# A change to a kernel

A Trainium2 kernel in raw Bass. Each change is traced through the code before it is run; then its result is given, and at the end why.

## The inputs

From the reference program:

~~~python
D_MODEL = 1024
BATCH = 1
SEQ = 1024
DEPTH = 1
DEC_BATCH = 8
DEC_SEQ = 16
PAST_LEN = 512
CHUNK = 64
N_META = 16
HEAD_DIM = 64
FOX_HEADS = 8
SWA_HEADS = 8
SWA_KV_HEADS = 2
WINDOW = 128
WINDOW_CHUNKS = WINDOW // CHUNK
SWA_BUF = min(WINDOW, PAST_LEN)
D_FF = 4 * D_MODEL
ROPE_THETA = 10000.0
Q_BLOCK = 128
EPS = 1e-6
FORGET_BIAS_INIT = 3.0
FOX_W = FOX_HEADS * HEAD_DIM
SWA_QW = SWA_HEADS * HEAD_DIM
SWA_KVW = SWA_KV_HEADS * HEAD_DIM
IN_SIZES = (FOX_W, FOX_W, FOX_W, FOX_HEADS, SWA_QW, SWA_KVW, SWA_KVW, D_MODEL, D_MODEL)
D_IN = sum(IN_SIZES)
kernel_name = "fox_swa_sink_meta_streaming_encoder_step"
_drawn_inputs = setup_inputs
def setup_inputs(seed: int = 0) -> dict:
    key = jax.random.key(seed)
    ks = jax.random.split(key, 20)
    nrm = lambda k, shape, scale: jax.random.normal(k, shape, jnp.float32) * scale
    return {
        'x_prompt': nrm(ks[0], (BATCH, SEQ, D_MODEL), 1.0),
        'x_sample': nrm(ks[1], (DEC_BATCH, DEC_SEQ, D_MODEL), 1.0),
        'cache_fox_k': nrm(ks[2], (DEPTH, DEC_BATCH, PAST_LEN, FOX_HEADS, HEAD_DIM), 1.0),
        'cache_fox_v': nrm(ks[3], (DEPTH, DEC_BATCH, PAST_LEN, FOX_HEADS, HEAD_DIM), 1.0),
        'cache_fox_logf': jax.nn.log_sigmoid(FORGET_BIAS_INIT + nrm(ks[4], (DEPTH, DEC_BATCH, PAST_LEN, FOX_HEADS), 1.0)),
        'cache_swa_k': nrm(ks[5], (DEPTH, DEC_BATCH, SWA_BUF, SWA_KV_HEADS, HEAD_DIM), 1.0),
        'cache_swa_v': nrm(ks[6], (DEPTH, DEC_BATCH, SWA_BUF, SWA_KV_HEADS, HEAD_DIM), 1.0),
        'meta_tokens': nrm(ks[7], (N_META, D_MODEL), 1.0),
        'w_in': nrm(ks[8], (DEPTH, D_MODEL, D_IN), D_MODEL ** -0.5),
        'b_forget': FORGET_BIAS_INIT + nrm(ks[9], (DEPTH, FOX_HEADS), 0.1),
        'attn_sinks': nrm(ks[10], (DEPTH, SWA_HEADS), 0.5),
        'w_o_fox': nrm(ks[11], (DEPTH, FOX_W, D_MODEL), FOX_W ** -0.5),
        'w_o_swa': nrm(ks[12], (DEPTH, SWA_QW, D_MODEL), SWA_QW ** -0.5),
        'w_out': nrm(ks[13], (DEPTH, D_MODEL, D_MODEL), D_MODEL ** -0.5),
        'g_pre_mix': 1.0 + nrm(ks[14], (DEPTH, D_MODEL), 0.05),
        'g_post_mix': 1.0 + nrm(ks[15], (DEPTH, D_MODEL), 0.05),
        'g_pre_mlp': 1.0 + nrm(ks[16], (DEPTH, D_MODEL), 0.05),
        'g_post_mlp': 1.0 + nrm(ks[17], (DEPTH, D_MODEL), 0.05),
        'w_up': nrm(ks[18], (DEPTH, D_MODEL, D_FF), D_MODEL ** -0.5),
        'w_down': nrm(ks[19], (DEPTH, D_FF, D_MODEL), D_FF ** -0.5),
    }
def setup_inputs(seed=0):
    import zlib
    import numpy as np
    out = dict(_drawn_inputs(seed))
    spreads = {}
    factors = {'attn_sinks': 8.0}
    for name, (base, spread) in spreads.items():
        noise = np.random.default_rng([zlib.crc32(name.encode()), seed]).standard_normal(out[name].shape)
        drawn = base * np.exp(spread * noise) if base else spread * noise
        out[name] = __import__('jax').numpy.asarray(drawn.astype(out[name].dtype))
    for name, factor in factors.items():
        out[name] = (out[name] * factor).astype(out[name].dtype)
    return out
~~~

## The kernel

This version passes the check below. Parts that the changes do not touch are left out, as marked.

~~~python
from contextlib import ExitStack
import concourse.bass as bass
from concourse import mybir
P = 128
F32 = mybir.dt.float32
F32R = mybir.dt.float32r
ALU = mybir.AluOpType
ACT = mybir.ActivationFunctionType
AX_X = mybir.AxisListType.X
D = 1024
KT = D // P
META, SEQ, STREAMS, NEW = 16, 1024, 8, 16
PAST, SBUF_WIN = 512, 128
SAMPLE = STREAMS * NEW
TOK = SEQ + SAMPLE
# ... lines 16 to 20 left out
DFF = 4 * D
# ... lines 22 to 31 left out
TT = TOK // P
GRP = 4
NGRP = DFF // (GRP * P)
# ... lines 35 to 57 left out
    def __init__(self, b, per=0, it=0):
        self.n = b + per * it if per else b
        self.slot = b % 2
        self.nth = b // 2 + (per // 2) * it if per else b // 2
def layer(nc, I, O, scratch):
    o_scr, sig_scr, h_scr = scratch
    keep = ExitStack()
    with keep:
        def sb(name, shape, dt=F32, ctx=keep):
            return ctx.enter_context(nc.sbuf_tensor(name, shape, dt))
        def sem(name):
            return keep.enter_context(nc.semaphore(name))
        gb = [keep.enter_context(nc.psum_tensor(f"gb{c}", [P, 512], F32)) for c in range(3)]
        sc = [keep.enter_context(nc.psum_tensor(f"sc{c}", [P, 512], F32)) for c in range(2)]
        tp = [keep.enter_context(nc.psum_tensor(f"tp{c}", [P, 512], F32)) for c in range(2)]
        po = keep.enter_context(nc.psum_tensor("po", [P, 512], F32))
        dn = [sc[0], sc[1], tp[0], tp[1]]
        hb = [po, gb[2]]
        raw = [sb(f"raw{s}", [P, 1024]) for s in range(2)]
# ... lines 77 to 151 left out
        Oh = sb("Oh", [P, KT * TOK], F32R, B1)
        Ol = sb("Ol", [P, KT * TOK], F32R, B1)
# ... lines 154 to 171 left out
        yacc = sb("yacc", [P, TT * D], ctx=B3)
# ... lines 173 to 177 left out
        hend = sb("hend", [P, TT * D], ctx=E1)
        gend = sb("gend", [P, D], ctx=E1)
        jend = sb("jend", [P, D], ctx=E1)
        E1.close()
        Xh3 = Xh[:, :].rearrange("p (k n) -> p k n", k=KT)
        Xl3 = Xl[:, :].rearrange("p (k n) -> p k n", k=KT)
        Mh3 = Mh[:, :].rearrange("p (k n) -> p k n", k=KT)
        Ml3 = Ml[:, :].rearrange("p (k n) -> p k n", k=KT)
        Oh3 = Oh[:, :].rearrange("p (k n) -> p k n", k=KT)
        Ol3 = Ol[:, :].rearrange("p (k n) -> p k n", k=KT)
        raw_full = [sem(f"raw_full{s}") for s in range(2)]
        w_hi, w_lo = sem("w_hi"), sem("w_lo")
        gemm_done = sem("gemm_done")
        bank_free = [sem(f"bank_free{c}") for c in range(3)]
        tp_full = sem("tp_full")
        tp_free = [sem(f"tp_free{s}") for s in range(2)]
        sc_full, sc_free = sem("sc_full"), sem("sc_free")
        cst_in, cst_r = sem("cst_in"), sem("cst_r")
        x_in = [sem(f"x_in{t}") for t in range(10)]
# ... lines 197 to 203 stand in the diff
        es_done, tot_done = sem("es_done"), sem("tot_done")
        gate_1, sig_done, sig_out = sem("gate_1"), sem("sig_done"), sem("sig_out")
        rope_sh, rope_a, rope_b = sem("rope_sh"), sem("rope_a"), sem("rope_b")
        vb_done, kb_out = sem("vb_done"), sem("kb_out")
        swa_cur, q_moved, qk_moved = sem("swa_cur"), sem("q_moved"), sem("qk_moved")
        c_in = [sem(f"c_in{e}") for e in range(2)]
        sam_free, s_stage, s_cs, s_red = sem("sam_free"), sem("s_stage"), sem("s_cs"), sem("s_red")
        s_exp, s_sum, s_scl = sem("s_exp"), sem("s_sum"), sem("s_scl")
        sg_in = [sem(f"sg_in{e}") for e in range(2)]
        o_hi, o_lo, m_sum, m_hi, m_lo = sem("o_hi"), sem("o_lo"), sem("m_sum"), sem("m_hi"), sem("m_lo")
        wo_hi, wo_lo = sem("wo_hi"), [sem(f"wo_lo{e}") for e in range(2)]
        g2_in, g3_in, rv_done = sem("g2_in"), sem("g3_in"), sem("rv_done")
        xr_in = [sem(f"xr_in{e}") for e in range(2)]
        dn_full, dn_free = sem("dn_full"), sem("dn_free")
        hT_full, hT_free, h_hi = sem("hT_full"), [sem(f"hT_free{e}") for e in range(2)], sem("h_hi")
        h_done, hn_done, sq_a, sq_b = sem("h_done"), sem("hn_done"), sem("sq_a"), sem("sq_b")
        h_out = [sem(f"h_out{e}") for e in range(2)]
        u_hi, u_sq, u_lo, d_hi, d_lo = sem("u_hi"), sem("u_sq"), sem("u_lo"), sem("d_hi"), sem("d_lo")
        yn_done, y_done, y_out = sem("yn_done"), [sem(f"y_done{e}") for e in range(2)], sem("y_out")
        def cols_of(w, c0, reg=None, step=0):
            v = w.rearrange("(k p) n -> p k n", p=P)
            cs_ = bass.ds(reg * step + c0, P) if step else slice(c0, c0 + P)
            return [(lambda d: d[:, 0:4, :], v[:, 0:4, cs_]), (lambda d: d[:, 4:8, :], v[:, 4:8, cs_])]
        def cols_qb(reg):
            v = I["w_in"].rearrange("(k p) n -> p k n", p=P)
            return [(lambda d, g=g: d[:, :, g * DH:(g + 1) * DH],
                     v[:, :, bass.ds(reg * DH + (COL_QB + g * 4 * DH), DH)]) for g in range(2)]
        def cols_gate(g0, reg=None, step=0):
            return cols_of(I["w_in"], COL_GA + g0 * P, reg, step * P)
        def load(sp, U, parts):
            if not isinstance(U.n, int) or U.n >= 2:
                sp.wait_ge(w_lo, U.n - 1)
            dst = raw[U.slot][:, :].rearrange("p (k n) -> p k n", k=KT)
            for part, src in parts:
                sp.dma_start(part(dst), src).then_inc(raw_full[U.slot], 16)
        def hi(act, U, used=None):
            act.wait_ge(raw_full[U.slot], U.nth * 32 + 32)
            if not isinstance(U.n, int) or U.n >= 2:
                act.wait_ge(gemm_done, U.n * 3 - 3 if used is None else used)
            nc.scalar.activation(wh[U.slot][:, :], raw[U.slot][:, :], ACT.Copy).then_inc(w_hi, 1)
        def lo(pool, U):
            pool.wait_ge(w_hi, U.n + 1)
            nc.gpsimd.tensor_tensor(wl[U.slot][:, :], raw[U.slot][:, :], wh[U.slot][:, :].bitcast(F32),
                                    ALU.subtract).then_inc(w_lo, 1)
        def gemm(pe, U, c, cols, between=()):
            if c == 0:
                pe.wait_ge(w_lo, U.n + 1)
# ... lines 251 to 260 left out
            last.then_inc(gemm_done, 1)
# ... lines 262 to 267 left out
        def gemm_wait(eng, U, c):
            eng.wait_ge(gemm_done, U.n * 3 + (c + 1))
        def four(bank):
            return bank[:, :].rearrange("p (j n) -> p j n", j=4)
        XROWS = [META] + [P] * 9
# ... lines 273 to 275 left out
        def norm_sp(sp):
            sp.dma_start(ident[:, :], I["cst"][:, C_ID:C_ID + P]).then_inc(cst_in, 16)
            sp.dma_start(cst[:, :], I["cst"]).then_inc(cst_in, 16)
            for t in range(10):
                sp.dma_start(xt[t][0:XROWS[t], :], XSRC[t]).then_inc(x_in[t], 16)
                if t == 1:
                    load(sp, Unit(0), cols_of(I["w_in"], COL_F))
                    sp.dma_start(gpre[:, :], I["g_pre_mix"].to_broadcast([P, D])).then_inc(g_in, 16)
                    load(sp, Unit(1), cols_of(I["w_in"], COL_QA))
            sp.wait_ge(x_chain, 1)
            sp.dma_start(sinkb, I["attn_sinks"].to_broadcast([P, HEADS])).then_inc(g_in, 16)
            sp.dma_start(bf, I["b_forget"].rearrange("o h -> h o")).then_inc(g_in, 16)
            for h in range(HEADS):
                row = (h % 4) * 32 + (h // 4) * 16
                sp.dma_start(sinkrow[row:row + 16, :], I["attn_sinks"][:, h:h + 1].to_broadcast([16, 1])).then_inc(g_in, 16)
        def norm_act(act):
            act.wait_ge(x_chain, 1)
            for t in range(10):
                act.wait_ge(x_in[t], 16)
                if t:
                    act.wait_ge(ssq_done, t)
                nc.scalar.activation(junk[0:XROWS[t], :], xt[t][0:XROWS[t], :], ACT.Square,
                                     accum_out=ssq[0:XROWS[t], t:t + 1]).then_inc(ssq_done, 1)
            act.wait_ge(rstd_done, 1)
            nc.scalar.activation(rstd[:, 0:10], rv[:, 0:10], ACT.Sqrt).then_inc(sq_done, 1)
# ... lines 301 to 308 left out
        def rsqrt_dve(v, n, base, y0_ready, y0_count):
# ... lines 310 to 312 left out
            nc.vector.tensor_tensor(t1, y, y, ALU.mult).then_inc(x_chain, 1)
            v.wait_ge(x_chain, base + 1)
            nc.vector.tensor_tensor(t2, t1, w, ALU.mult).then_inc(x_chain, 1)
            v.wait_ge(x_chain, base + 2)
            nc.vector.tensor_scalar(t1, t2, -0.5, 1.5, ALU.mult, ALU.add).then_inc(x_chain, 1)
            v.wait_ge(x_chain, base + 3)
            nc.vector.tensor_tensor(y, y, t1, ALU.mult).then_inc(x_chain, 1)
            v.wait_ge(x_chain, base + 4)
        def norm_dve(v):
# ... lines 322 to 326 left out
            nc.vector.tensor_scalar(var[:, 0:10], ssq[:, 0:10], 1.0 / D, EPS, ALU.mult, ALU.add).then_inc(x_chain, 1)
# ... lines 328 to 331 left out
            for t in range(11):
                if t < 10:
                    n = XROWS[t]
                    nc.vector.scalar_tensor_tensor(xt[t][0:n, :], xt[t][0:n, :], rstd[0:n, t:t + 1], gpre[0:n, :],
                                                   ALU.mult, ALU.mult).then_inc(xs_done, 1)
# ... lines 337 to 373 left out
        def round_fill(pe, R, blocks, n=P, m=P):
# ... lines 375 to 391 left out
        def lf_dve_z(v, c):
            a, b = CHUNK_ALL[c]
            gemm_wait(v, Unit(U_F), c)
            nc.vector.tensor_scalar(lz[:, a:b], gb[c][0:8, 0:b - a], bf, None, ALU.add).then_inc(bank_free[c], 1)
# ... lines 396 to 453 left out
        def gate_store(sp, g):
            sp.wait_ge(sig_done, g * 3 + 3)
            dst = sig_scr[g * P:g * P + P, :] if isinstance(g, int) else sig_scr[bass.ds(g * P, P), :]
# ... lines 457 to 677 left out
        def fox_turn_kv(pe, S, j):
            src, U = (nC, S.own[2]) if j < 3 else (nB, S.own[1])
# ... lines 680 to 691 left out
        def fox_setup_act(act, S):
# ... lines 693 to 697 left out
            for j in range(6):
                R = A_.round(j)
                dst = vcur if j < 3 else ktm
# ... lines 701 to 795 left out
        def fox_step_sp(sp, S, qb=None):
# ... lines 797 to 810 left out
        def swa_pre_pe(pe):
# ... lines 812 to 814 left out
            src = [ktm[:, c:c + P] for c in vcols] + [kbT[:, S0 - P:S0], kbT[:, S0:S0 + P]]
# ... lines 816 to 903 left out
        def swa_step_sp(sp, S, after=None):
# ... lines 905 to 1036 left out
        def sam_rest_act(act, S, following):
            for j, dst, src in ((4, KwT[:, :], slice(0, P)), (6, vn[:, 0:512], slice(0, NEW))):
                R = S.round(j)
                act.wait_ge(tp_full, R.n + 1)
                nc.scalar.activation(dst, tp[R.slot][src, 0:dst.shape[1]], ACT.Copy).then_inc(tp_free[R.slot], 1)
            gate_act(act, S.U, 1, S.b + 8)
            act.wait_ge(s_red, S.b * 5 + 5)
            nc.scalar.activation(Ps[:, 0:512], sc[0][:, :], ACT.Exp, bias=nms[:, 0:1], accum_out=sms[:, 0:1]).then_inc(sc_free, 1)
            nc.scalar.activation(Ps[:, 512:528], sc[1][:, 0:NEW], ACT.Exp, bias=nms[:, 0:1], accum_out=sms[:, 1:2]).then_inc(s_exp, 1)
            nc.scalar.activation(Pw[:, 0:160], sc[1][:, 32:192], ACT.Exp, bias=nms[:, 1:2], accum_out=sms[:, 2:3]).then_inc(sc_free, 1)
# ... lines 1047 to 1054 left out
        def sam_rest_dve(v, S, following):
            R = S.round(5)
            v.wait_ge(tp_full, R.n + 1)
            nc.vector.tensor_tensor_scan(cs[:, 0:512], one8[:, :], tp[R.slot][0:8, :], 0.0,
                                         ALU.mult, ALU.add).then_inc(tp_free[R.slot], 1)
# ... lines 1060 to 1062 left out
            nc.vector.tensor_tensor_scan(cs[:, 512:528], one8[:, 0:NEW], lf16[:, :], cs[:, 511:512],
                                         ALU.mult, ALU.add).then_inc(s_cs, 1)
# ... lines 1065 to 1074 left out
            nc.vector.tensor_scalar(nms[:, 1:2], mxs[:, 2:3], sinkrow, -1.0, ALU.max, ALU.mult).then_inc(s_red, 1)
            v.wait_ge(sc_free, S.chunk(1).n + 1)
            v.wait_ge(s_exp, S.b * 2 + 2)
            nc.vector.tensor_tensor(tots[:, 0:1], sms[:, 0:1], sms[:, 1:2], ALU.add).then_inc(s_sum, 1)
            nc.vector.tensor_tensor(tots[:, 1:2], sms[:, 2:3], sms[:, 3:4], ALU.add).then_inc(s_sum, 1)
# ... lines 1080 to 1082 left out
            nc.vector.tensor_scalar(Ps[:, 0:528], Ps[:, 0:528], invs[:, 0:1], None, ALU.mult).then_inc(s_scl, 1)
            nc.vector.tensor_scalar(Pw[:, 0:160], Pw[:, 0:160], invs[:, 1:2], None, ALU.mult).then_inc(s_scl, 1)
# ... lines 1085 to 1111 left out
        MIX_G = 3 * U_MIX
# ... lines 1113 to 1120 left out
        def enter_mix(eng):
            eng.wait_ge(gemm_done, MIX_G)
            eng.wait_ge(o_done, OREADY)
            eng.wait_ge(sig_out, 16 * 16)
        def mix_load(sp, f):
            if f >= 3:
                sp.wait_ge(tp_full, MIX_RB + 2 * (f - 2))
            sp.dma_start(ot[f % 3][:, :], o_scr[P * f:P * f + P, :]).then_inc(x_in[f], 16)
        def sg_load(sp, s, f, reg=None):
            for dst, base in ((sga, 0), (sgb, D)):
                rows = slice(base + f * P, base + f * P + P) if reg is None else bass.ds(reg * (2 * P) + (base + f * P), P)
                sp.dma_start(dst[s][:, :], sig_scr[rows, :]).then_inc(sg_in[s], 16)
        def split_o_pe(pe, t):
            pe.wait_ge(x_in[t], 32)
            for h in range(2):
                round_fill(pe, Count(MIX_RB + 2 * t + h), [ot[t % 3][:, P * (4 * h + j):P * (4 * h + j) + P] for j in range(4)])
        def split_act(act, t, H3, rb, banks, sem_full, sem_hi, n0):
            for h in range(2):
                act.wait_ge(sem_full, rb + 2 * t + h + 1)
                nc.scalar.activation(H3[:, 4 * h:4 * h + 4, P * t:P * t + P], four(banks[h]), ACT.Copy).then_inc(sem_hi, 1)
        def split_dve(v, t, H3, L3, banks, sem_hi, free):
            for h in range(2):
                v.wait_ge(sem_hi, 2 * t + h + 1)
                nc.vector.tensor_tensor(L3[:, 4 * h:4 * h + 4, P * t:P * t + P], four(banks[h]),
                                        H3[:, 4 * h:4 * h + 4, P * t:P * t + P].bitcast(F32), ALU.subtract).then_inc(free[h], 1)
# ... lines 1146 to 1151 left out
        def mix_pe(pe, M, y, c):
            if y == 0 and c == 0:
                pe.wait_ge(w_lo, M.U.n + 1)
# ... lines 1155 to 1164 left out
            last.then_inc(gemm_done, 1)
        def mix_dve(v, M, y, c):
# ... lines 1167 to 1169 left out
            v.wait_ge(gemm_done, M.g + (3 * y + c + 1))
            nc.vector.tensor_tensor(s_, gb[c][:, 0:384], s_, ALU.mult).then_inc(bank_free[c], 1)
# ... lines 1172 to 1178 left out
        def mix_pool(pool, M, c):
            pool.wait_ge(bank_free[c], M.used + 2)
            s_ = sga[M.s][:, 384 * c:384 * c + 384]
            nc.gpsimd.tensor_tensor(s_, s_, sgb[M.s][:, 384 * c:384 * c + 384], ALU.add).then_inc(m_sum, 1)
# ... lines 1183 to 1197 left out
        OUT_G = MIX_G + 48
        xrows = [I["x_prompt"][0, P * t:P * t + P, :] for t in range(8)] + [XSRC[9]]
# ... lines 1200 to 1203 left out
        def out_sp(sp):
            for k in range(8):
                U = Unit(U_OUT + k)
                if k < 2:
                    sp.wait_ge(w_lo, U.n - 1)
                else:
                    sp.wait_ge(wo_lo[k % 2], k // 2)
                dst = raw[U.slot][:, :].rearrange("p (k n) -> p k n", k=KT)
                for part_, src in row_parts(I["w_out"][P * k:P * k + P, :]):
                    sp.dma_start(part_(dst), src).then_inc(raw_full[U.slot], 16)
            sp.wait_ge(gemm_done, OUT_G)
            sp.wait_ge(m_lo, 24)
            sp.dma_start(gpost[:, :], I["g_post_mix"].to_broadcast([P, D])).then_inc(g2_in, 16)
            sp.dma_start(gmlp[:, :], I["g_pre_mlp"].to_broadcast([P, D])).then_inc(g2_in, 16)
            for t in range(TT + 2):
                if t < TT:
# ... lines 1220 to 1225 stand in the diff
        def out_hi(act, k):
            U = Unit(U_OUT + k)
            act.wait_ge(raw_full[U.slot], U.nth * 32 + 32)
            act.wait_ge(gemm_done, OUT_G)
            nc.scalar.activation(woh[:, D * k:D * k + D], raw[U.slot][:, :], ACT.Copy).then_inc(wo_hi, 1)
        def out_lo(eng, tt, k):
            U = Unit(U_OUT + k)
            eng.wait_ge(wo_hi, k + 1)
            tt(wol[:, D * k:D * k + D], raw[U.slot][:, :], woh[:, D * k:D * k + D].bitcast(F32),
               ALU.subtract).then_inc(wo_lo[k % 2], 1)
        def out_pe(pe, tiles):
            pe.wait_ge(m_lo, 24)
            for t in tiles:
                if t >= 2:
                    pe.wait_ge(dn_free, 2 * (t - 1))
            for k in range(KT):
                if 0 in tiles:
                    pe.wait_ge(wo_lo[k % 2], k // 2 + 1)
                for t in tiles:
                    ts = slice(P * t, P * t + P)
                    for h in range(2):
                        bank = dn[(2 * t + h) % 4]
                        hs = slice(D * k + 512 * h, D * k + 512 * h + 512)
                        for j, (m_, w_) in enumerate(((Mh3, woh), (Mh3, wol), (Ml3, woh))):
                            last = nc.tensor.matmul(bank[:, :], m_[:, k, ts], w_[:, hs],
                                                    start=(k == 0 and j == 0), stop=(k == KT - 1 and j == 2))
                        if k == KT - 1:
                            last.then_inc(dn_full, 1)
        def out_turn(pe, t):
            pe.wait_ge(hn_done, t + 1)
            for h in range(2):
                if t:
                    pe.wait_ge(hT_free[h], t)
                for j in range(4):
                    last = nc.tensor.transpose(four(hb[h])[:, j, :], xr[t % 2][:, P * (4 * h + j):P * (4 * h + j) + P], ident[:, :])
                last.then_inc(hT_full, 1)
        stat = small[:, 48:160]
# ... lines 1263 to 1270 left out
        def norm_var(v, ss, w, r, add=None):
            if add is not None:
                link.do(v, nc.vector.tensor_tensor(ss, ss, add, ALU.add))
            link.do(v, nc.vector.tensor_scalar(w, ss, 1.0 / D, EPS, ALU.mult, ALU.add))
            nc.vector.reciprocal(r, w).then_inc(rv_done, 1)
        def norm_newton(v, y, w, t1):
            link.do(v, nc.vector.tensor_tensor(t1, y, y, ALU.mult))
            link.do(v, nc.vector.tensor_tensor(t1, t1, w, ALU.mult))
            link.do(v, nc.vector.tensor_scalar(t1, t1, -0.5, 1.5, ALU.mult, ALU.add))
            link.do(v, nc.vector.tensor_tensor(y, y, t1, ALU.mult))
        def st(c, t, n=1):
            return stat[:, 16 * (t % 2) + c:16 * (t % 2) + c + n]
        def out_act_a(act, t):
            for h in range(2):
                act.wait_ge(dn_full, 2 * t + h + 1)
                if t:
                    act.wait_ge(sq_b, t)
                nc.scalar.activation(jk[:, 512 * h:512 * h + 512], dn[(2 * t + h) % 4][:, :], ACT.Square,
                                     accum_out=st(h, t)).then_inc(sq_a, 1)
            act.wait_ge(rv_done, 2 * t + 1)
            nc.scalar.activation(st(4, t), st(3, t), ACT.Sqrt).then_inc(sq_done, 1)
        def out_act_b(act, t):
            act.wait_ge(h_done, t + 1)
            act.wait_ge(sq_a, 2 * t + 2)
            nc.scalar.activation(jk[:, :], tb[t % 2][:, :], ACT.Square, accum_out=st(8, t)).then_inc(sq_b, 1)
            act.wait_ge(rv_done, 2 * t + 2)
            nc.scalar.activation(st(11, t), st(10, t), ACT.Sqrt).then_inc(sq_done, 1)
        def stored(eng):
            eng.wait_ge(h_out[0], 16 * (TT // 2 + 1))
            eng.wait_ge(h_out[1], 16 * (TT // 2))
        def out_dve_a(v, t):
            v.wait_ge(sq_a, 2 * t + 2)
            norm_var(v, st(0, t), st(2, t), st(3, t), st(1, t))
            v.wait_ge(sq_done, 2 * t + 2)
            norm_newton(v, st(4, t), st(2, t), st(5, t))
            if t >= 2:
                v.wait_ge(h_out[t % 2], 16 * (t // 2))
            for h in range(2):
                hs = slice(512 * h, 512 * h + 512)
                nc.vector.scalar_tensor_tensor(tb[t % 2][:, hs], dn[(2 * t + h) % 4][:, :], st(4, t), gpost[:, hs],
                                               ALU.mult, ALU.mult).then_inc(dn_free, 1)
        def out_pool(pool, t):
            pool.wait_ge(dn_free, 2 * t + 2)
            pool.wait_ge(xr_in[t % 2], 16 * (t // 2 + 1))
            nc.gpsimd.tensor_tensor(tb[t % 2][:, :], tb[t % 2][:, :], xr[t % 2][:, :], ALU.add).then_inc(h_done, 1)
        def out_dve_b(v, t):
            v.wait_ge(sq_b, t + 1)
            norm_var(v, st(8, t), st(9, t), st(10, t))
            v.wait_ge(sq_done, 2 * t + 3)
            norm_newton(v, st(11, t), st(9, t), st(12, t))
            nc.vector.scalar_tensor_tensor(xr[t % 2][:, :], tb[t % 2][:, :], st(11, t), gmlp[:, :],
                                           ALU.mult, ALU.mult).then_inc(hn_done, 1)
        UP_B = U_MIX + 16
        DB = 2 * TT
# ... lines 1325 to 1333 stand in the diff
                        rows = I["w_down"][bass.ds(g * (GRP * P) + P * j, P), :]
                        parts = row_parts(rows)
                    else:
                        sp.wait_ge(w_lo, g * GRP + (WB + j))
                        v = I["w_up"].rearrange("(k p) n -> p k n", p=P)
                        cs_ = bass.ds(g * (GRP * P) + P * j, P)
                        parts = [(lambda d, i=i: d[:, 4 * i:4 * i + 4, :], v[:, 4 * i:4 * i + 4, cs_]) for i in range(2)]
# ... lines 1341 to 1356 stand in the diff
            if down:
                pool.wait_ge(d_hi, g * GRP + (j + 1))
                hi_, lo_, done = dh[:, D * j:D * j + D], dl[:, D * j:D * j + D], d_lo
            else:
                pool.wait_ge(w_hi, g * GRP + (WB + j + 1))
                hi_, lo_, done = wh[j % 2][:, :], wl[j % 2][:, :], w_lo
            nc.gpsimd.tensor_tensor(lo_, raw[U.slot][:, :], hi_.bitcast(F32), ALU.subtract).then_inc(done, 1)
        def mlp_up_pe(pe, g, j, c):
            if c == 0:
                pe.wait_ge(w_lo, g * GRP + (WB + j + 1))
            if j == 0:
                for h in range(2):
                    pe.wait_ge(hT_free[h], 3 * c + 3)
            pe.wait_ge(bank_free[c], g * 4 + (UP_B + j))
            a = 384 * c
            for k in range(KT):
                ws = slice(P * k, P * k + P)
                for i, (w_, x_) in enumerate(((wh, Mh3), (wl, Mh3), (wh, Ml3))):
                    last = nc.tensor.matmul(gb[c][:, 0:384], w_[j % 2][:, ws], x_[:, k, a:a + 384],
                                            start=(k == 0 and i == 0), stop=(k == KT - 1 and i == 2))
            last.then_inc(gemm_done, 1)
        def mlp_up_act(act, g, j, c):
            m = 3 * j + c
            act.wait_ge(gemm_done, g * 12 + (OUT_G + m + 1))
            act.wait_ge(u_lo, g * 12 + (U_B + m - 1))
            act.wait_ge(dn_full, g * 18 + DB)
            nc.scalar.activation(rl[m % 2], gb[c][:, 0:384], ACT.Relu).then_inc(bank_free[c], 1)
            act.wait_ge(bank_free[c], g * 4 + (UP_B + j + 1))
            us = slice(TOK * j + 384 * c, TOK * j + 384 * c + 384)
            nc.scalar.activation(Uh[:, us], rl[m % 2], ACT.Square).then_inc(u_hi, 1)
        def mlp_up_dve(v, g, j, c):
            m = 3 * j + c
            us = slice(TOK * j + 384 * c, TOK * j + 384 * c + 384)
            v.wait_ge(bank_free[c], g * 4 + (UP_B + j + 1))
            v.wait_ge(u_lo, g * 12 + (U_B + m))
            nc.vector.tensor_tensor(rl2, rl[m % 2], rl[m % 2], ALU.mult).then_inc(u_sq, 1)
            v.wait_ge(u_sq, g * 12 + (m + 1))
            v.wait_ge(u_hi, g * 12 + (m + 1))
            nc.vector.tensor_tensor(Ul[:, us], rl2, Uh[:, us].bitcast(F32), ALU.subtract).then_inc(u_lo, 1)
        U_B = 2
        def mlp_down_pe(pe, g, t, h):
            q = 2 * t + h
            pe.wait_ge(dn_free, g * 18 + (DB + q - 2))
            if q < 3:
                pe.wait_ge(dn_free, DB)
            if h == 0 and t % 3 == 0:
                pe.wait_ge(u_lo, g * 12 + (U_B + 10 + t // 3))
            if q == 0:
                pe.wait_ge(d_lo, g * GRP + (GRP + 1))
            for j in range(GRP):
                us = slice(TOK * j + P * t, TOK * j + P * t + P)
                ds_ = slice(D * j + 512 * h, D * j + 512 * h + 512)
                for i, (u_, d_) in enumerate(((Uh, dh), (Uh, dl), (Ul, dh))):
                    last = nc.tensor.matmul(dn[q % 3][:, :], u_[:, us], d_[:, ds_],
                                            start=(j == 0 and i == 0), stop=(j == GRP - 1 and i == 2))
            last.then_inc(dn_full, 1)
        def mlp_down_dve(v, g, t, h):
# ... lines 1414 to 1419 stand in the diff
        def end_sp(sp):
            sp.wait_ge(gemm_done, OUT_G + 12 * NGRP)
            stored(sp)
            sp.dma_start(gend[:, :], I["g_post_mlp"].to_broadcast([P, D])).then_inc(g3_in, 16)
            for t in range(TT):
                sp.dma_start(hend[:, D * t:D * t + D], h_scr[P * t:P * t + P, :]).then_inc(x_in[t], 16)
            for t in range(TT):
# ... lines 1427 to 1454 stand in the diff
                pool.wait_ge(yn_done, t + 1)
                pool.wait_ge(x_in[t], 48 if t < 8 else 32)
                nc.gpsimd.tensor_tensor(yt, yt, ht, ALU.add).then_inc(y_done[0], 1)
        block = keep.enter_context(nc.Block())
        def attention_done(eng):
            eng.wait_ge(kb_out, 16 * 7)
# ... lines 1461 to 1470 left out
        def _(sp):
            norm_sp(sp)
            load(sp, Unit(2), cols_of(I["w_in"], COL_KA))
            load(sp, Unit(3), cols_of(I["w_in"], COL_VA))
            load(sp, Unit(4), cols_gate(0))
            load(sp, Unit(5), cols_of(I["w_in"], COL_QA + P))
            fox_step_sp(sp, FoxStep(0))
            fox_step_sp(sp, FoxStep(1))
            fox_step_sp(sp, FoxStep(2), cols_of(I["w_in"], COL_KB))
# ... lines 1480 to 1489 left out
            with sp.Fori(0, 3) as it:
# ... lines 1491 to 1495 left out
            sg_load(sp, 0, 0)
            sg_load(sp, 1, 1)
            with sp.Fori(0, 3) as it:
                for s in range(2):
                    M = Mix(it, s)
                    load(sp, ahead(M.U), mix_parts(2 + s, it))
                    sp.wait_ge(m_lo, M.f * 3 + 3)
                    sg_load(sp, s, 2 + s, it)
            out_sp(sp)
            with sp.Fori(0, NGRP) as g:
                mlp_sp(sp, g)
            end_sp(sp)
        @block.scalar
        def _(act):
            norm_act(act)
            hi(act, Unit(2))
            lf_act_(act)
            for c in range(3):
                q_read(act, Unit(1), c, 0)
# ... lines 1515 to 1517 left out
            with act.Fori(1, 3) as it:
# ... lines 1519 to 1521 left out
            with act.Fori(0, 3) as it:
# ... lines 1523 to 1527 left out
            for t in range(8):
                split_act(act, t, Oh3, MIX_RB, tp, tp_full, o_hi, 0)
# ... lines 1530 to 1533 left out
                if more:
                    hi(act, ahead(M.U), used=M.g + 6)
            with act.Fori(0, 3) as it:
                for s in range(2):
                    mix_step(Mix(it, s), True)
            for s in range(2):
                mix_step(Mix(3, s), False)
# ... lines 1541 to 1564 stand in the diff
            for c in range(3):
                lf_dve_z(v, c)
            lf_dve(v)
            for n, dst, r in ((2, nB, 3), (3, nC, 0)):
                for c in range(3):
                    kv_read(v, Unit(n), c, 0, dst, r)
            fox_step_dve(v, FoxStep(0))
            with v.Fori(1, 3) as it:
                fox_step_dve(v, FoxStep(None, it))
            fox_step_dve(v, FoxStep(3))
            with v.Fori(0, 3) as it:
# ... lines 1576 to 1578 left out
            nc.vector.memset(one8[:, :], 1.0).then_inc(one_set, 1)
            v.wait_ge(one_set, 1)
            streams(v, sam_dve_gate0, sam_rest_dve)
            enter_mix(v)
            for t in range(8):
                split_dve(v, t, Oh3, Ol3, tp, o_hi, tp_free)
            v.wait_ge(o_hi, 17)
            nc.vector.tensor_tensor(Ol3[:, :, SEQ:TOK], osT3[:, :, :], Oh3[:, :, SEQ:TOK].bitcast(F32),
                                    ALU.subtract).then_inc(o_lo, 1)
            with v.Fori(0, 4) as it:
                for s in range(2):
                    mix_tile_dve(v, Mix(it, s))
# ... lines 1591 to 1615 stand in the diff
                lo(pool, Unit(n))
            pool.wait_ge(tp_full, NORM_R)
            pool.wait_ge(tp_free[1], NORM_R // 2)
            for s in range(2):
                nc.gpsimd.memset(u[s][:, :], 0.0).then_inc(zero_u, 1)
            for n in range(2, 6):
                lo(pool, Unit(n))
            fox_step_pool(pool, FoxStep(0))
            with pool.Fori(1, 3) as it:
# ... lines 1625 to 1627 left out
            with pool.Fori(0, 3) as it:
                swa_step_pool(pool, SwaStep(None, it))
            fox_buffers_free(pool)
            for t_ in (qz, qzs):
                nc.gpsimd.memset(t_[:, :], 0.0).then_inc(zero_s, 1)
            swa_step_pool(pool, SwaStep(3))
            attention_done(pool)
            for t_ in (Ps, Pw):
                nc.gpsimd.memset(t_[:, :], 0.0).then_inc(zero_s, 1)
            pool.wait_ge(zero_s, 4)
            with pool.Fori(0, 4) as it:
# ... lines 1639 to 1642 left out
                if more:
                    lo(pool, ahead(M.U))
            with pool.Fori(0, 3) as it:
                for s in range(2):
                    mix_step(Mix(it, s), True)
            for s in range(2):
# ... lines 1649 to 1666 stand in the diff
            norm_pe(pe)
            for n in (1, 2, 3):
                for c in range(3):
                    gemm(pe, Unit(n), c, CHUNK_ALL[c])
            pe.wait_ge(cst_r, 2)
            pe.wait_ge(zero_u, 2)
            fox_step_pe(pe, FoxStep(0))
            with pe.Fori(1, 3) as it:
# ... lines 1675 to 1677 left out
            pe.sem_inc(sam_free, 2)
            with pe.Fori(0, 3) as it:
# ... lines 1680 to 1683 left out
                split_o_pe(pe, t)
            with pe.Fori(0, 4) as it:
                for s in range(2):
                    mix_tile_pe(pe, Mix(it, s))
            out_pe(pe, (0, 1))
            for t in range(2, TT):
# ... lines 1690 to 1703 stand in the diff
    row = np.arange(P)
    cst[:, C_ID:C_ID + P] = np.eye(P, dtype=np.float32)
    cst[:, C_MASK:C_MASK + P] = np.where(row[None, :] <= row[:, None], 0.0, -BIG)
    band = np.zeros((P, META + 2 * P), np.float32)
    band[P // 2:, META:META + 64] = BIG
    band[:P // 2, META + 192:META + 256] = BIG
# ... lines 1710 to 1722 left out
_INS = ["x_prompt", "x_sample", "cache_fox_k", "cache_fox_v", "cache_fox_logf", "cache_swa_k", "cache_swa_v",
        "meta_tokens", "w_in", "b_forget", "attn_sinks", "w_o_fox", "w_o_swa", "w_out", "g_pre_mix", "g_post_mix",
        "g_pre_mlp", "g_post_mlp", "w_up", "w_down"]
# ... lines 1726 to 1731 left out
def kernel(**inputs):
# ... lines 1733 to 1736 left out
    arrays, I = {}, {}
    for name, a in [(n, inputs[n]) for n in _INS] + list(tables().items()):
        a = np.ascontiguousarray(a)
        arrays[f"in_{name}"] = a
        I[name] = nc.dram_tensor(f"in_{name}", a.shape, F32, kind="ExternalInput").ap()
    for name in ("w_in", "w_o_fox", "w_o_swa", "w_out", "w_up", "w_down"):
        I[name] = I[name].rearrange("o k n -> (o k) n")
# ... lines 1744 to 1753 left out
~~~

## The check

Each version is built for the chip and then run in the instruction-level simulator with its race detector on. The run must end, and the outputs must be finite and agree with the reference within bounds. A version can fail by a data race, a semaphore race, a deadlock, NaN or inf, wrong values, a read of memory that it has not written, or a refusal by the build. The simulator fills memory that was never written with NaN and refuses most reads of bytes that still belong to an earlier tile.

## Change 1, to the kernel above

~~~diff
--- before.py
+++ after.py
@@ -197,7 +197,7 @@
         g_in, ssq_done, rstd_done, x_chain = sem("g_in"), sem("ssq_done"), sem("rstd_done"), sem("x_chain")
         sq_done, xs_done, x_hi, x_lo = sem("sq_done"), sem("xs_done"), sem("x_hi"), sem("x_lo")
         lf_chain, lf_act, lf_done, lf_out = sem("lf_chain"), sem("lf_act"), sem("lf_done"), sem("lf_out")
-        zero_u, zero_s, y_zero, one_set = sem("zero_u"), sem("zero_s"), sem("y_zero"), sem("one_set")
+        zero_u, zero_s, one_set = sem("zero_u"), sem("zero_s"), sem("one_set")
         cur_copied, kv_out, tab_in = sem("cur_copied"), sem("kv_out"), sem("tab_in")
         nm_done, p_done, sum_inv, m_done = sem("nm_done"), sem("p_done"), sem("sum_inv"), sem("m_done")
         pv_done, o_done, o_out = sem("pv_done"), sem("o_done"), sem("o_out")
@@ -1220,6 +1220,8 @@
                     if t >= 2:
                         sp.wait_ge(hT_full, 2 * (t - 1))
                     sp.dma_start(xr[t % 2][:, :], xrows[t]).then_inc(xr_in[t % 2], 16)
+                if t in (3, 5):
+                    mlp_sp_early(sp, t // 4)
                 if 0 <= t - 1 < TT:
                     sp.wait_ge(h_done, t)
                     sp.dma_start(h_scr[P * (t - 1):P * t, :], tb[(t - 1) % 2][:, :]).then_inc(h_out[(t - 1) % 2], 16)
@@ -1325,9 +1327,22 @@
         WB = U_OUT
         def mlp_unit(g, j, down):
             return Unit(U_MLP + 2 * j + down, 2 * GRP, g)
+        def early(g, j, down):
+            return isinstance(g, int) and g == 0 and j < 2 and not down
+        def mlp_sp_early(sp, j):
+            if j == 0:
+                sp.wait_ge(wo_lo[1], 4)
+            else:
+                sp.wait_ge(w_lo, WB + 1)
+            U = mlp_unit(0, j, 0)
+            dst = raw[U.slot][:, :].rearrange("p (k n) -> p k n", k=KT)
+            for part_, src in cols_of(I["w_up"], P * j):
+                sp.dma_start(part_(dst), src).then_inc(raw_full[U.slot], 16)
         def mlp_sp(sp, g):
             for j in range(GRP):
                 for down in (0, 1):
+                    if early(g, j, down):
+                        continue
                     U = mlp_unit(g, j, down)
                     if down:
                         sp.wait_ge(d_lo, g * GRP + (j + 1))
@@ -1341,16 +1356,25 @@
                     dst = raw[U.slot][:, :].rearrange("p (k n) -> p k n", k=KT)
                     for part_, src in parts:
                         sp.dma_start(part_(dst), src).then_inc(raw_full[U.slot], 16)
+        def begun(g, j, c):
+            return isinstance(g, int) and g == 0 and j == 0 and c < 2
+        def groups(eng, group):
+            group(0)
+            with eng.Fori(1, NGRP - 1) as g:
+                group(g)
+            group(NGRP - 1)
         def mlp_hi(act, g, j, down):
             U = mlp_unit(g, j, down)
             act.wait_ge(raw_full[U.slot], U.nth * 32 + 32)
             if down:
                 act.wait_ge(dn_full, g * 18 + DB)
                 act.wait_ge(hT_full, 2 * TT)
+                if isinstance(g, int) and g == 0:
+                    stored(act)
                 nc.scalar.activation(dh[:, D * j:D * j + D], raw[U.slot][:, :], ACT.Copy).then_inc(d_hi, 1)
             else:
-                act.wait_ge(gemm_done, g * 12 + (OUT_G + 3 * j - 3))
-                act.wait_ge(gemm_done, OUT_G)
+                if j >= 2 or not isinstance(g, int) or g > 0:
+                    act.wait_ge(gemm_done, g * 12 + (OUT_G + 3 * j - 3))
                 nc.scalar.activation(wh[j % 2][:, :], raw[U.slot][:, :], ACT.Copy).then_inc(w_hi, 1)
         def mlp_lo(pool, g, j, down):
             U = mlp_unit(g, j, down)
@@ -1414,6 +1438,11 @@
             q = 2 * t + h
             ys = yacc[:, D * t + 512 * h:D * t + 512 * h + 512]
             v.wait_ge(dn_full, g * 18 + (DB + q + 1))
+            if isinstance(g, int) and g == 0:
+                if q == 0:
+                    stored(v)
+                nc.vector.tensor_copy(ys, dn[q % 3][:, :]).then_inc(dn_free, 1)
+                return
             if q == 0:
                 v.wait_ge(dn_free, g * 18 + DB)
             nc.vector.tensor_tensor(ys, dn[q % 3][:, :], ys, ALU.add).then_inc(dn_free, 1)
@@ -1427,28 +1456,29 @@
                 sp.wait_ge(y_done[t % 2], t // 2 + 1)
                 sp.dma_start(yrows[t], yacc[:, D * t:D * t + D]).then_inc(y_out, 16)
             sp.wait_ge(y_out, 16 * TT)
-        def end_act(act):
-            for t in range(TT):
-                act.wait_ge(dn_free, DB + 18 * (NGRP - 1) + 2 * t + 2)
-                if t:
-                    act.wait_ge(sq_b, TT + t)
-                nc.scalar.activation(jend[:, :], yacc[:, D * t:D * t + D], ACT.Square,
-                                     accum_out=stat[:, 32 + t:33 + t]).then_inc(sq_b, 1)
-            act.wait_ge(rv_done, 2 * TT + 1)
-            nc.scalar.activation(stat[:, 62:71], stat[:, 52:61], ACT.Sqrt).then_inc(sq_done, 1)
-        def end_dve(v):
-            v.wait_ge(sq_b, 2 * TT)
-            norm_var(v, stat[:, 32:41], stat[:, 42:51], stat[:, 52:61])
-            v.wait_ge(sq_done, 2 * TT + 2)
-            norm_newton(v, stat[:, 62:71], stat[:, 42:51], stat[:, 72:81])
+        def end_act(act, t):
+            if t == 0:
+                act.wait_ge(gemm_done, OUT_G + 12 * NGRP)
+            else:
+                act.wait_ge(sq_b, TT + t)
+            act.wait_ge(dn_free, DB + 18 * (NGRP - 1) + 2 * t + 2)
+            nc.scalar.activation(jend[:, :], yacc[:, D * t:D * t + D], ACT.Square,
+                                 accum_out=stat[:, 32 + t:33 + t]).then_inc(sq_b, 1)
+            act.wait_ge(rv_done, 2 * TT + t + 1)
+            nc.scalar.activation(stat[:, 62 + t:63 + t], stat[:, 52 + t:53 + t], ACT.Sqrt).then_inc(sq_done, 1)
+        def end_dve(v, t):
+            one = lambda c: stat[:, c + t:c + t + 1]
+            v.wait_ge(sq_b, TT + t + 1)
+            norm_var(v, one(32), one(42), one(52))
+            v.wait_ge(sq_done, 2 * TT + 2 + t)
+            norm_newton(v, one(62), one(42), one(72))
             v.wait_ge(g3_in, 16)
-            for t in range(TT):
-                yt, ht = yacc[:, D * t:D * t + D], hend[:, D * t:D * t + D]
-                nc.vector.scalar_tensor_tensor(yt, yt, stat[:, 62 + t:63 + t], gend[:, :], ALU.mult, ALU.mult).then_inc(yn_done, 1)
-                if t % 2:
-                    v.wait_ge(yn_done, t + 1)
-                    v.wait_ge(x_in[t], 48 if t < 8 else 32)
-                    nc.vector.tensor_tensor(yt, yt, ht, ALU.add).then_inc(y_done[1], 1)
+            yt, ht = yacc[:, D * t:D * t + D], hend[:, D * t:D * t + D]
+            nc.vector.scalar_tensor_tensor(yt, yt, one(62), gend[:, :], ALU.mult, ALU.mult).then_inc(yn_done, 1)
+            if t % 2:
+                v.wait_ge(yn_done, t + 1)
+                v.wait_ge(x_in[t], 48 if t < 8 else 32)
+                nc.vector.tensor_tensor(yt, yt, ht, ALU.add).then_inc(y_done[1], 1)
         def end_pool(pool):
             for t in range(0, TT, 2):
                 yt, ht = yacc[:, D * t:D * t + D], hend[:, D * t:D * t + D]
@@ -1541,24 +1571,32 @@
             for k in range(8):
                 out_hi(act, k)
             act.wait_ge(m_lo, 24)
-            for t in range(TT + 1):
-                if t < TT:
-                    out_act_a(act, t)
-                    out_act_b(act, t)
+            for t in range(TT):
+                out_act_a(act, t)
+                out_act_b(act, t)
                 if t >= 1:
                     split_act(act, t - 1, Mh3, 0, hb, hT_full, h_hi, 0)
-            with act.Fori(0, NGRP) as g:
-                mlp_hi(act, g, 0, 0)
-                mlp_hi(act, g, 1, 0)
+                if t in (3, 5):
+                    mlp_hi(act, 0, t // 4, 0)
+            mlp_up_act(act, 0, 0, 0)
+            mlp_up_act(act, 0, 0, 1)
+            split_act(act, TT - 1, Mh3, 0, hb, hT_full, h_hi, 0)
+            def group(g):
+                if not isinstance(g, int) or g > 0:
+                    mlp_hi(act, g, 0, 0)
+                    mlp_hi(act, g, 1, 0)
                 mlp_hi(act, g, 0, 1)
                 for j in range(GRP):
                     for c in range(3):
-                        mlp_up_act(act, g, j, c)
+                        if not begun(g, j, c):
+                            mlp_up_act(act, g, j, c)
                     if j + 2 < GRP:
                         mlp_hi(act, g, j + 2, 0)
                     if j + 1 < GRP:
                         mlp_hi(act, g, j + 1, 1)
-            end_act(act)
+            groups(act, group)
+            for t in range(TT):
+                end_act(act, t)
         @block.vector
         def _(v):
             norm_dve(v)
@@ -1591,25 +1629,27 @@
             for k in range(1, 8, 2):
                 out_lo(v, nc.vector.tensor_tensor, k)
             v.wait_ge(g2_in, 32)
-            for t in range(TT + 1):
-                if t < TT:
-                    out_dve_a(v, t)
-                    out_dve_b(v, t)
+            v.sem_inc(u_lo, U_B)
+            for t in range(TT):
+                out_dve_a(v, t)
+                out_dve_b(v, t)
                 if t >= 1:
                     split_dve(v, t - 1, Mh3, Ml3, hb, h_hi, hT_free)
-            stored(v)
-            v.wait_ge(hT_full, 2 * TT)
-            nc.vector.memset(yacc[:, :], 0.0).then_inc(y_zero, 1)
-            v.wait_ge(y_zero, 1)
-            v.sem_inc(u_lo, U_B)
-            with v.Fori(0, NGRP) as g:
+            mlp_up_dve(v, 0, 0, 0)
+            mlp_up_dve(v, 0, 0, 1)
+            split_dve(v, TT - 1, Mh3, Ml3, hb, h_hi, hT_free)
+            def group(g):
                 for j in range(GRP):
                     for c in range(3):
-                        mlp_up_dve(v, g, j, c)
+                        if not begun(g, j, c):
+                            mlp_up_dve(v, g, j, c)
                 for t in range(TT):
                     for h in range(2):
                         mlp_down_dve(v, g, t, h)
-            end_dve(v)
+                    if isinstance(g, int) and g > 0 and t:
+                        end_dve(v, t - 1)
+            groups(v, group)
+            end_dve(v, TT - 1)
         @block.gpsimd
         def _(pool):
             for n in range(2):
@@ -1649,18 +1689,23 @@
                 mix_step(Mix(3, s), False)
             for k in range(0, 8, 2):
                 out_lo(pool, nc.gpsimd.tensor_tensor, k)
+            pool.wait_ge(wo_lo[0], 4)
+            pool.sem_inc(d_lo, 1)
             for t in range(TT):
                 out_pool(pool, t)
-            pool.sem_inc(d_lo, 1)
-            with pool.Fori(0, NGRP) as g:
-                mlp_lo(pool, g, 0, 0)
-                mlp_lo(pool, g, 1, 0)
+                if t in (3, 5):
+                    mlp_lo(pool, 0, t // 4, 0)
+            def group(g):
+                if not isinstance(g, int) or g > 0:
+                    mlp_lo(pool, g, 0, 0)
+                    mlp_lo(pool, g, 1, 0)
                 mlp_lo(pool, g, 0, 1)
                 for j in range(GRP):
                     if j + 2 < GRP:
                         mlp_lo(pool, g, j + 2, 0)
                     if j + 1 < GRP:
                         mlp_lo(pool, g, j + 1, 1)
+            groups(pool, group)
             end_pool(pool)
         @block.tensor
         def _(pe):
@@ -1690,14 +1735,18 @@
                 out_pe(pe, (t,))
                 out_turn(pe, t - 2)
             out_turn(pe, TT - 2)
+            mlp_up_pe(pe, 0, 0, 0)
+            mlp_up_pe(pe, 0, 0, 1)
             out_turn(pe, TT - 1)
-            with pe.Fori(0, NGRP) as g:
+            def group(g):
                 for j in range(GRP):
                     for c in range(3):
-                        mlp_up_pe(pe, g, j, c)
+                        if not begun(g, j, c):
+                            mlp_up_pe(pe, g, j, c)
                 for t in range(TT):
                     for h in range(2):
                         mlp_down_pe(pe, g, t, h)
+            groups(pe, group)
 def tables():
     import numpy as np
     cst = np.zeros((P, C_ALL), np.float32)
~~~

### Trace

1. Diff in order.
 - The semaphore list loses `y_zero`.
 - `out_sp` calls `mlp_sp_early(sp, t // 4)` at t = 3 and 5 (`raw`, `raw_full`).
 - `early`, `mlp_sp_early` and a `continue` in `mlp_sp` are added.
 - `begun` and `groups` are added. `mlp_hi` changes its `gemm_done` waits and gets `stored(act)` for the first group.
 - `mlp_down_dve` copies instead of adding when g is 0 (`yacc`, `dn`).
 - `end_act` and `end_dve` become per tile (`stat`, `sq_b`, `rv_done`, `sq_done`, `yn_done`).
 - The scalar, vector, gpsimd and tensor blocks move two up weights and two up chunks into the out phase and run their groups through `groups`.
 - `d_lo` and `u_lo` increments move earlier.
 - The lines of the sync block lie between hunks and do not change.

2. Early load of up block 0. At t = 3 the sync engine waits `wo_lo[1], 4`. Does that free the raw slot, whichever parity it has? At t = 2 it passed `sp.wait_ge(h_done, 2)`. `h_done` 2 follows `dn_free`, hence `dn_full`, hence all matmuls of tiles 0 and 1, and those follow `wo_lo[0]` = 4 and `wo_lo[1]` = 4. Both raw slots have been read by then, so the early load is ordered.

3. Early load of up block 1, at t = 5, waits `w_lo, WB + 1`. The increment comes from `mlp_lo(pool, 0, 0, 0)`, after `out_pool(3)`. That one waits for `mlp_hi(act, 0, 0, 0)`, after `split_act(2)`. `split_act(2)` needs `hT_full` 6 from `out_turn(pe, 2)`, after `out_pe` of tile 4, which needs `dn_free` 6. Tile 3's `xr` load was issued before the early load. No member of this chain waits on the sync engine's t = 5, so there is no cycle. Block 0 has been read by both engines when block 1 lands.

4. Counts on `raw_full` for the up slot. Let n0 be `nth` of `mlp_unit(0, 0, 0)`. Units are `U_MLP + 2 * j + down`, so every up unit shares one slot and `nth` is n0 + j. Early block 0 brings the semaphore to 32(n0+1), early block 1 to 32(n0+2). The scalar engine waits for these two values at t = 3 and 5. They agree. After the pool's second early `mlp_lo`, `w_lo` is WB + 2.

5. Who skips blocks 0 and 1 afterwards? `mlp_sp` has `if early(g, j, down): continue`, and `early` returns `isinstance(g, int) and g == 0 and j < 2 and not down`. The caller in the sync block is `with sp.Fori(0, NGRP) as g: mlp_sp(sp, g)`. No hunk covers it: the hunk at 1427 ends in `end_pool`, the following one starts at 1541, in the scalar block. The value from `Fori` is a loop variable: the code uses it inside `bass.ds(...)` and tests `not isinstance(U.n, int)` to recognise it. The four compute engines call `group(0)` with a Python 0; the sync engine does not. So `early` is False for every j at trace time, and the skip is never emitted.

6. The sync engine's first loop trip, by hand:
 - j = 0 up: `sp.wait_ge(w_lo, g * GRP + (WB + j))` is WB, long met. Two DMAs rewrite the up slot with block 0 and add 32 to `raw_full`, toward 32(n0+3).
 - j = 0 down: `d_lo` ≥ 1, met by the moved `pool.sem_inc(d_lo, 1)`. The loads go to the other slot.
 - j = 1 up: `w_lo` ≥ WB + 1. The value is already WB + 2 or soon reaches it through the early work, not through a reader of the reload. Two DMAs write block 1 into the same bytes of the up slot.
 Nothing waits for the reload of block 0 to land before the reload of block 1 is issued. The Trainium skill's DMA page says that two DMAs through one engine and queue are not ordered and that only the completion semaphore orders them. These are two unordered writes to `raw[U.slot]`.

7. Does a reader meet it as well? `mlp_hi(act, 0, 2, 0)` waits for 32(n0+3). The block 0 reload alone supplies that value, so the wait can pass while the reload of block 1, or the load of block 2, is still writing. `j = 2` up waits `w_lo` ≥ WB + 2, already true after the early phase. Reader and writer of the slot are unordered, and the data is block 0 or 1 where block 2 is wanted. The waits of later up units stay two loads behind, so values can be wrong too, and `raw_full` can be met by increments of different loads. The first unordered pair is the DMA write pair of step 6.

8. Removed `gemm_done` wait in `mlp_hi`. Up blocks 0 and 1 of the first group write `wh[0]`, `wh[1]` without `OUT_G`. `out_hi` on the same engine had waited for `gemm_done, OUT_G`, after all mix readers. The pool's `wl` writes follow through `w_hi`. This closes.

9. Two early up chunks. c = 0, 1 use `gb[0]` and `gb[1]`; `hb` is `[po, gb[2]]`, so `out_turn(8)` touches neither. `hT_free[h]` ≥ 3 and 6 cover tiles 0 to 5, columns 0 to 767. `mlp_up_act` waits `dn_full` ≥ 18, and all `out_pe` calls were issued before. Tile 7's split precedes on both engines, so `out_turn(8)`'s wait `hT_free` ≥ 8 is met. The placement of `Uh` and `rl` beside `xr` is left out and cannot be judged.

10. Zero fill removed. The first group's copy writes every `ys` of `yacc` before group 1 adds, behind `stored(v)` at q = 0; `dn_full` beyond 18 is behind the PE's last transposes. The later `dn_free` wait at q = 0 of group 1 covers the copies.

11. Tail. For the last group `g` is NGRP - 1, an int above 0, so `end_dve(v, t - 1)` runs for t = 1 to 8 and tile 8 after. `rv_done` 2·9 + t + 1 and `sq_done` 19 + t + 1 = 2·TT + 2 + t match the per-tile increments. `end_act` waits only for its tile's `dn_free`, which precedes `end_dve` of that tile. No cycle shows.

12. Weighing. The early pipeline closes, but the duplicate up loads in the sync engine's first trip are emitted on every schedule. Their unordered writes to one raw slot come before the misread weights and before the ambiguous `raw_full` wait. A data race is the expected first failure, with a semaphore race on `raw_full` as the nearest alternative.

Verdict before the run: it fails with a data race (chance of passing: 4 in 100).

### Result

The version failed with a data race.

~~~text
RaceCondition: Single-core race (core 0)
WRITE(raw1) without proper synchronization with prior op WRITE(raw1) that updates raw_full1 to 880, but this WRITE only waited on raw_full1 >= 864. Both are SDMA packets (numbered per (queue, engine) ring, over the whole run, in the order their producers registered them): prior is packets on HWDGE queue of SP (qSPDynamicHW) engines 0,1,2,3,4,5,6,7,8,9,10,11,12,13,14,15 (#274 on engine 0); current is packets on HWDGE queue of SP (qSPDynamicHW) engines 0,1,2,3,4,5,6,7,8,9,10,11,12,13,14,15 (#278 on engine 0): same ring (engine 0), but no packet from #274 up to (not including) #278 carries DMB or [cut]
Prior Instruction I-570 :  SP DMACopy out=[dt.float32@raw1_set:[[1024, 128], [128, 4], [1, 128]], R64[SP_bcreg0_lo:SP_bcreg0_hi]] in=[dt.float32@in_w_up_set:R[SP_tmp_568][[4096, 128], [524288, 4], [1, 128]], R64[SP_bcreg0_lo:SP_bcreg0_hi]] queue=qSPDynamicHW mode=Copy oob_is_err=True cce_op=AluOpType.bypass single_packet=False ant_dge_precooked=True  update:S[raw_full1]+=16
Current Instruction I-596 :  SP DMACopy out=[dt.float32@raw1_set:[[1024, 128], [128, 4], [1, 128]], R64[SP_bcreg0_lo:SP_bcreg0_hi]] in=[dt.float32@in_w_up_set:R[SP_tmp_594][[4096, 128], [524288, 4], [1, 128]], R64[SP_bcreg0_lo:SP_bcreg0_hi]] queue=qSPDynamicHW mode=Copy oob_is_err=True cce_op=AluOpType.bypass single_packet=False ant_dge_precooked=True  update:S[raw_full1]+=16
~~~

## Trying a fix

Steps 5 and 6 found it: I-570 is the reload of up block 0, lifting `raw_full1` to 880, and I-596 the reload of block 1, which knows only 864, the early loads' total. The sync engine needs trip 0 with a Python 0, so `early` skips both.

~~~diff
--- before.py
+++ after.py
@@ -1533,5 +1533,6 @@
                     sg_load(sp, s, 2 + s, it)
             out_sp(sp)
-            with sp.Fori(0, NGRP) as g:
+            mlp_sp(sp, 0)
+            with sp.Fori(1, NGRP) as g:
                 mlp_sp(sp, g)
             end_sp(sp)
~~~

With `g` a Python 0, `early` drops both reloads. The next write to the up slot is block 2, behind `w_lo` of WB + 2, which follows both readers of block 1, and its full count is again what `mlp_hi` awaits. Later trips keep their register arithmetic. The risk left is a hidden second fault: the early chunks write `Uh`, `Ul` and `rl` at addresses not printed. `bass.ds` with integers is a small build risk. Chance of passing: 77 in 100.

The patched version passed the check.

The pass confirms that, with trip 0 given a Python 0, the check finds no second fault behind the duplicates, and that `bass.ds` builds with integers. It does not prove the early hunks one by one, and the patched version was not run on a chip. The patch cures the fault: the duplicate loads are gone, no wait is added, and no early load or chunk is given up. The printed code shows no other caller to mend. One reading above needs to be narrower: I-570 and I-596 are the first halves of the two reloads, so 880 is the count after half of block 0's reload, whose second half brings it to 896, and 864 is the running count of the whole slot after the early loads.

## Why change 1 failed

The Trainium skill's page "DMA: Bandwidth & Descriptors" gives the rule: a shared queue does not order two DMAs' writes, and only the full completion count does. Before the change each up block was loaded once, and from the second block on its `w_lo` wait stood behind readers that had waited for the earlier load to land. A chip would be harmed (not run): `mlp_hi(act, 0, 2, 0)` waits for a count that the duplicates supply, so it can take a wrong block.

The trace in hindsight. The trace's verdict was right, and steps 5 and 6 decided it. One sentence of step 11 is false: `end_act` does not wait only for its tile's `dn_free`. It also waits for `gemm_done` at tile 0, for `sq_b` at later tiles, and for `rv_done`, which `end_dve` of the same tile raises. That `rv_done` wait comes after the `sq_b` increment that `end_dve` needs, so the conclusion that there is no cycle holds. The result settles the slot that step 4 left symbolic: it is `raw1`. The orderings that steps 2, 3 and 8 to 11 accept stand in the patched version too, as does the overlay of `Uh` and `rl` that step 9 left open because its lines are not printed; there only the simulator's pass speaks. The misread weights and ambiguous `raw_full` counts of step 7 come from the same duplicate loads, and the patched version has neither.

To carry over. When a first loop trip is peeled by a trace-time test such as `isinstance(g, int)`, check that every engine whose code the test is meant to change gets a Python integer for that trip; one such engine left in the full `Fori` can repeat work that the others have already consumed.
